# A change to a kernel

A Trainium2 kernel in raw Bass. Each change is traced through the code before it is run; then its result is given, and at the end why.

## The inputs

From the reference program:

~~~python
D_MODEL = 1024
BATCH = 1
SEQ = 128
DEPTH = 2
DEC_BATCH = 1
DEC_SEQ = 1024
PAST_LEN = 128
GRID_W = 64
N_MIXERS = 2
N_DIFF_LAYERS = (DEPTH + 1) // 2
N_GQA_LAYERS = DEPTH // 2
DIFF_HEADS = 8
DIFF_HEAD_DIM = 64
DIFF_WIDTH = DIFF_HEADS * 2 * DIFF_HEAD_DIM
GQA_HEADS = 16
GQA_KV_HEADS = 4
GQA_GROUP = GQA_HEADS // GQA_KV_HEADS
GQA_HEAD_DIM = 64
GQA_Q_WIDTH = GQA_HEADS * GQA_HEAD_DIM
GQA_KV_WIDTH = GQA_KV_HEADS * GQA_HEAD_DIM
ROPE_DIM = 64
ROPE_THETA = 10000.0
D_FF = 2816
CONV_WIDTH = 3
Q_BLOCK = 128
NORM_EPS = 1e-6
N_MOD = 6
kernel_name = "hybrid_diffattn_gqa_convffn_dit_step"
_drawn_inputs = setup_inputs
def setup_inputs(seed: int = 0) -> dict:
    key = jax.random.key(seed)
    ks = jax.random.split(key, 25)
    nrm = lambda k, shape: jax.random.normal(k, shape, jnp.float32)
    dh2 = 2 * DIFF_HEAD_DIM
    return {
        "x_prompt": nrm(ks[0], (BATCH, SEQ, D_MODEL)),
        "x_sample": nrm(ks[1], (DEC_BATCH, DEC_SEQ, D_MODEL)),
        "cache_k_diff": nrm(ks[2], (DEC_BATCH, N_DIFF_LAYERS, DIFF_HEADS, PAST_LEN, dh2)),
        "cache_v_diff": nrm(ks[3], (DEC_BATCH, N_DIFF_LAYERS, DIFF_HEADS, PAST_LEN, dh2)),
        "cache_k_gqa": nrm(ks[4], (DEC_BATCH, N_GQA_LAYERS, GQA_KV_HEADS, PAST_LEN, GQA_HEAD_DIM)),
        "cache_v_gqa": nrm(ks[5], (DEC_BATCH, N_GQA_LAYERS, GQA_KV_HEADS, PAST_LEN, GQA_HEAD_DIM)),
        "c": nrm(ks[6], (DEC_BATCH, D_MODEL)),
        "c_ctx": nrm(ks[7], (D_MODEL,)),
        "mod_w": nrm(ks[8], (DEPTH, D_MODEL, N_MOD * D_MODEL)) * D_MODEL ** -0.5,
        "mod_b": nrm(ks[9], (DEPTH, N_MOD * D_MODEL)) * 0.02,
        "norm_attn": 1.0 + 0.05 * nrm(ks[10], (DEPTH, D_MODEL)),
        "norm_ffn": 1.0 + 0.05 * nrm(ks[11], (DEPTH, D_MODEL)),
        "w_qkv_diff": nrm(ks[12], (N_DIFF_LAYERS, D_MODEL, 3 * DIFF_WIDTH)) * D_MODEL ** -0.5,
        "w_o_diff": nrm(ks[13], (N_DIFF_LAYERS, DIFF_WIDTH, D_MODEL)) * DIFF_WIDTH ** -0.5,
        "lambda_diff": 0.1 * nrm(ks[14], (N_DIFF_LAYERS, 4, DIFF_HEAD_DIM)),
        "subln_diff": 1.0 + 0.05 * nrm(ks[15], (N_DIFF_LAYERS, dh2)),
        "w_qkv_gqa": nrm(ks[16], (N_GQA_LAYERS, D_MODEL, GQA_Q_WIDTH + 2 * GQA_KV_WIDTH)) * D_MODEL ** -0.5,
        "w_o_gqa": nrm(ks[17], (N_GQA_LAYERS, GQA_Q_WIDTH, D_MODEL)) * GQA_Q_WIDTH ** -0.5,
        "q_norm_gqa": 1.0 + 0.05 * nrm(ks[18], (N_GQA_LAYERS, GQA_HEAD_DIM)),
        "k_norm_gqa": 1.0 + 0.05 * nrm(ks[19], (N_GQA_LAYERS, GQA_HEAD_DIM)),
        "w_up": nrm(ks[20], (DEPTH, D_MODEL, 2 * D_FF)) * D_MODEL ** -0.5,
        "conv_w": nrm(ks[21], (DEPTH, CONV_WIDTH, 2 * D_FF)) * CONV_WIDTH ** -0.5,
        "conv_b": nrm(ks[22], (DEPTH, 2 * D_FF)) * 0.02,
        "w_down": nrm(ks[23], (DEPTH, D_FF, D_MODEL)) * D_FF ** -0.5,
        "final_norm": 1.0 + 0.05 * nrm(ks[24], (D_MODEL,)),
    }
def setup_inputs(seed=0):
    import zlib
    import numpy as np
    out = dict(_drawn_inputs(seed))
    spreads = {}
    factors = {'cache_k_gqa': 5.487, 'cache_v_gqa': 5.064, 'q_norm_gqa': 8.0, 'conv_b': 3.801}
    for name, (base, spread) in spreads.items():
        noise = np.random.default_rng([zlib.crc32(name.encode()), seed]).standard_normal(out[name].shape)
        drawn = base * np.exp(spread * noise) if base else spread * noise
        out[name] = __import__('jax').numpy.asarray(drawn.astype(out[name].dtype))
    for name, factor in factors.items():
        out[name] = (out[name] * factor).astype(out[name].dtype)
    return out
~~~

## The kernel

This version passes the check below. Parts that the changes do not touch are left out, as marked.

~~~python
from collections import namedtuple
from contextlib import ExitStack
import numpy as np
import concourse.bass as bass
from concourse import mybir
F32 = mybir.dt.float32
F32R = mybir.dt.float32r
ALU = mybir.AluOpType
ACT = mybir.ActivationFunctionType
AX = mybir.AxisListType
P = 128
D = 1024
KC = D // P
NS = 1024
NP = 128
T = NS + NP
TT = T // P
NB = 384
NN = T // NB
# ... lines 20 to 22 left out
HEADS = 8
DH = 64
# ... lines 25 to 45 left out
class Ring:
# ... lines 47 to 49 left out
        self.before, self.per_head, self.head = before, per_head, head
        self.index = 0 if head is None else head
    def bank(self, name):
        return WORK + (self.before + self.names[name]) % 2
    def earlier(self, name):
        return self.index * (self.per_head // 2) + (self.before + self.names[name]) // 2
    def done(self, name):
        return self.index * self.per_head + self.before + self.names[name] + 1
# ... lines 58 to 61 left out
    def wait_read(self, eng, free, name):
        eng.wait_ge(*self.read(free, name))
    def read(self, free, name):
        return free[self.bank(name)], self.earlier(name) + 1
# ... lines 66 to 83 left out
def build(nc, a):
# ... lines 85 to 87 left out
    with ctx:
# ... lines 89 to 92 left out
        g.ones_v = sb("ones_v", [P, 1])
        g.ones_h = sb("ones_h", [P, 2])
        g.half = sb("half", [P, 16])
        g.par = sb("par", [P, 5 * P])
        g.mod = sb("mod", [P, 2 * NMOD, 2])
        g.sc = sb("sc", [P, KC, 32])
        g.coef = sb("coef", [P, 4, KC, 2])
# ... lines 100 to 105 stand in the diff
        g.wl = sb("wl", [P, 2, KC, P], F32R)
        g.one = sb("one", [P, 1])
        g.oh_save = nc.dram_tensor("oh_save", [HEADS, P, T], F32, kind="Internal").ap()
        g.ol_save = nc.dram_tensor("ol_save", [HEADS, P, T], F32, kind="Internal").ap()
        with ExitStack() as s:
            g.x = s.enter_context(nc.sbuf_tensor("x_a", [P, KC, T], F32))
            phase_input(g)
        for layer in range(2):
            with ExitStack() as s:
                (phase_diff_attention, phase_gqa_attention)[layer](g)
            with ExitStack() as s:
                g.x = s.enter_context(nc.sbuf_tensor(f"x_{layer}", [P, KC, T], F32))
# ... lines 118 to 142 left out
    pe.matmul(out, w_lo, m_hi, start=False, stop=False)
    return pe.matmul(out, w_hi, m_lo, start=False, stop=stop)
def linear_bank(g, pe, bank, wh, wl, n):
    for k in range(KC):
        last = product(pe, g.PS[:, bank, 0:NB], wh[:, k, :], wl[:, k, :], g.Hh[:, k, n * NB:(n + 1) * NB],
# ... lines 148 to 150 left out
def load_out_weights(g, eng, layer, m, sem):
# ... lines 152 to 154 left out
    rows = g.a.w_o_gqa[0].rearrange("(p u i d) n -> u d p i n", p=2, u=2, i=4)
    for u in range(2):
        for p in range(2):
            eng.dma_start(g.wr[u * DH:(u + 1) * DH, m % 2, 4 * p:4 * p + 4, :],
                          rows[u, :, p, :, m * P:(m + 1) * P]).then_inc(sem, 16)
def first_out_weights(g, sp, b, layer):
    load_out_weights(g, sp, layer, 0, b.wo_in0)
    load_out_weights(g, sp, layer, 1, b.wo_in1)
def first_out_weights_hi(g, act, b, layer, m):
    act.wait_ge((b.wo_in0, b.wo_in1)[m], 16 * OUT_DMAS[layer])
    act.activation(g.wh[:, m, :, :], g.wr[:, m, :, :], ACT.Copy).then_inc(b.wo_hi, 1)
def first_out_weights_lo(g, pool, b, m):
    pool.wait_ge(b.wo_hi, m + 1)
    pool.tensor_tensor(g.wl[:, m, :, :], g.wr[:, m, :, :], g.wh[:, m, :, :].bitcast(F32), ALU.subtract).then_inc(b.wo_lo, 1)
OUT_LOADS = 16 * 2 * (HEADS - 1)
def load_outputs(g, sp, b):
    for k in range(HEADS - 1):
        sp.dma_start(g.Hh[:, k, :].bitcast(F32), g.oh_save[k]).then_inc(b.o_in, 16)
        sp.dma_start(g.Hl[:, k, :].bitcast(F32), g.ol_save[k]).then_inc(b.o_in, 16)
def store_output(g, pool, b, h, p, last, y, start):
    t0, n = PAIRS[p]
# ... lines 176 to 180 left out
    else:
        hi, lo = b.yh[:, 0:n * P], b.yl[:, 0:n * P]
        pool.wait_ge(b.y_out, 16 * pieces + 16)
    pool.tensor_tensor(hi, y, g.one[:, :].to_broadcast([P, n * P]), ALU.mult).then_inc(b.y_split, 1)
    pool.wait_ge(b.y_split, pieces + start + 1)
    pool.tensor_tensor(lo, y, hi.bitcast(F32), ALU.subtract).then_inc(b.y_split, 1)
    if not last:
        pool.wait_ge(b.y_split, pieces + start + 2)
        for save, part in ((g.oh_save, hi), (g.ol_save, lo)):
            pool.dma_start(save[bass.ds(h, 1), :, cols].rearrange("o p t -> (o p) t"), part.bitcast(F32)).then_inc(b.y_out, 16)
# ... lines 191 to 204 left out
    def __init__(self, g, b, index, which, order, stat_banks, full=None):
        self.g, self.b, self.index, self.which, self.order = g, b, index, which, order
# ... lines 207 to 213 left out
        self.full = full
# ... lines 215 to 230 left out
        done = sums_before(self.order, e)
# ... lines 232 to 303 left out
def phase_input(g):
# ... lines 305 to 317 left out
    with stack, nc.Block() as block:
        @block.sync
        def _(sp):
# ... lines 321 to 339 left out
            sp.dma_start(b.lrow[:, :, :].rearrange("p a d -> p (a d)"),
                         a.lambda_diff.rearrange("l a d -> (l a d)").partition_broadcast(P)).then_inc(b.lam_in, 16)
# ... lines 342 to 352 left out
        def _(act):
# ... lines 354 to 366 left out
            for j in range(2):
                act.wait_ge(w_in[j], 16)
                act.activation(g.wh[:, j, :, :], g.wr[:, j, :, :], ACT.Copy).then_inc(b.w_hi, 1)
# ... lines 370 to 372 left out
            act.activation(b.mrow[:, :], PS[:, 2, :], ACT.Copy).then_inc(b.mod_row, 1)
# ... lines 374 to 377 left out
        def _(pool):
            pool.memset(b.rows[:, :, :], 0.0).then_inc(b.zeroed, 1)
# ... lines 380 to 392 left out
            pool.memset(g.ones_h[0:DH, 0:1], 1.0 / DH).then_inc(b.const, 1)
            pool.wait_ge(b.const, 9)
            pool.memset(g.ones_h[DH:P, 1:2], 1.0 / DH).then_inc(b.const, 1)
# ... lines 396 to 451 left out
        def _(dve):
# ... lines 453 to 466 left out
            def guard(n):
                dve.wait_ge(b.x_sq, 3 * n + 3)
                dve.tensor_scalar(b.ms[:, n, :], b.ss[:, 3 * n:3 * n + 3], 1.0 / D, EPS, ALU.mult, ALU.add).then_inc(b.ms_d, 1)
# ... lines 470 to 488 left out
def phase_trunk(g, layer):
# ... lines 490 to 510 left out
    with stack, nc.Block() as block:
        @block.sync
        def _(sp):
# ... lines 514 to 540 left out
            if nx:
# ... lines 542 to 548 left out
                sp.wait_ge(b.saved, 16 * NN)
        @block.scalar
        def _(act):
            def out_hi(m):
                act.wait_ge(w_in[m % 2], cw * (m // 2))
                act.wait_ge(b.wo_mm, WO_END[m - 2])
                act.activation(g.wh[:, m % 2, :, :], g.wr[:, m % 2, :, :], ACT.Copy).then_inc(b.w_hi, 1)
            def w_hi(i, j, fresh=False):
# ... lines 557 to 561 left out
                act.activation(g.wh[:, j % 2, :, :], g.wr[:, j % 2, :, :], ACT.Copy).then_inc(b.w_hi, 1)
# ... lines 563 to 583 left out
            def body(i, first, last):
                for j in range(4):
# ... lines 586 to 591 left out
                    act.activation(u[:, 2 + NS:2 + NS + NP], PS[:, s + 2, NS - 2 * NB:NB], ACT.Copy).then_inc(b.up_out, 1)
# ... lines 593 to 597 left out
                    if j >= 2:
# ... lines 599 to 603 left out
                        act.activation(b.ah[:, k, NS:T], b.c[:, 2 * k + 1, NS + 1:PADT], ACT.Copy).then_inc(b.a_hi, 1)
                    if j == 2:
                        act.wait_ge(b.d_in, 16 * (i + 1))
                        act.activation(b.dh[:, :, :], b.dr[:, :, :], ACT.Copy).then_inc(b.d_hi, 1)
            def next_hi(j):
                act.wait_ge(w_in[j], 3 * cw + 16 * (2 * GROUPS + 1 + j))
                act.wait_ge(b.up_mm, 4 * (GROUPS - 1) + 3 + j)
                act.activation(g.wh[:, j, :, :], g.wr[:, j, :, :], ACT.Copy).then_inc(b.w_hi, 1)
# ... lines 612 to 624 left out
        def _(pool):
# ... lines 626 to 647 left out
            def body(i, first, last):
                for j in range(4):
                    if not (last and j >= 2):
                        w_lo(i + (j + 2) // 4, (j + 2) % 4)
                    if j >= 2:
# ... lines 653 to 655 left out
                        pool.tensor_tensor(b.al[:, k, NS:T], b.c[:, 2 * k + 1, NS + 1:PADT],
                                           b.ah[:, k, NS:T].bitcast(F32), ALU.subtract).then_inc(b.a_lo, 1)
# ... lines 658 to 675 left out
        def _(pe):
# ... lines 677 to 714 left out
            def down_part(i, first_x, fresh=False, count=4):
                if first_x == 0:
                    pe.wait_ge(b.a_lo, 2 * i + 2)
                    pe.wait_ge(b.d_lo, i + 1)
                    if fresh:
                        pe.wait_ge(b.xr_d, KC * NN)
# ... lines 721 to 758 left out
        def _(dve):
            def conv(i, j, step):
# ... lines 761 to 765 left out
                if step == 0:
                    dve.wait_ge(b.up_out, 4 * i + j + 1)
                    dve.tensor_scalar(c, u[:, 0:PADT], tap(0), bias, ALU.mult, ALU.add).then_inc(b.conv, 1)
                else:
                    dve.wait_ge(b.conv, n + step)
                    dve.scalar_tensor_tensor(c, u[:, step:step + PADT], tap(step), c, ALU.mult, ALU.add).then_inc(b.conv, 1)
            def mult(i, j):
# ... lines 773 to 849 left out
def phase_final(g):
# ... lines 851 to 854 left out
    y_out = [b.y_out0, b.y_out1]
    with stack, nc.Block() as block:
        @block.tensor
        def _(pe):
            for t in range(TT):
                if t >= 4:
                    pe.wait_ge(b.y_d, t - 3)
# ... lines 862 to 868 left out
        def _(act):
            act.dma_start(b.w[:, :], a.final_norm.partition_broadcast(P)).then_inc(b.w_in, 16)
# ... lines 871 to 881 left out
        def _(dve):
            dve.wait_ge(b.w_in, 16)
            def mean(t):
                dve.wait_ge(b.sq_d, t + 1)
                dve.tensor_scalar(b.ms[:, t:t + 1], b.ss[:, t:t + 1], 1.0 / D, EPS, ALU.mult, ALU.add).then_inc(b.ms_d, 1)
            mean(0)
            for t in range(TT):
# ... lines 889 to 891 left out
                if t >= 2:
                    dve.wait_ge(y_out[t % 2], 16 * (t // 2))
                dve.scalar_tensor_tensor(two(b.y[:, t % 2, :]), tile(t), b.r[:, t:t + 1], two(b.w[:, :]), ALU.mult,
                                         ALU.mult).then_inc(b.y_d, 1)
        @block.sync
        def _(sp):
            for t in range(TT):
                sp.wait_ge(b.y_d, t + 1)
                dst = a.y_sample[0, t * P:(t + 1) * P, :] if t < QT else a.y_prompt[0, :, :]
                sp.dma_start(dst, b.y[:, t % 2, :]).then_inc(y_out[t % 2], 16)
# ... lines 902 to 933 left out
PAIRS = [(0, 2), (2, 2), (4, 2), (6, 2), (8, 1)]
# ... lines 935 to 940 left out
def phase_diff_attention(g):
# ... lines 942 to 955 left out
    free = {WORK: b.free0, WORK + 1: b.free1}
# ... lines 957 to 967 left out
        tiles = [("T", s - 1, i) for i in range(len(groups_of(s - 1)))]
        if s == STEPS - 1:
            last = tiles + [("PV", 4), ("ST", 3), ("ST", 4)] + [("W+",)] * ahead2 + [("BC", 3), ("BC", 4)]
# ... lines 971 to 987 left out
    def load_slice(eng, h, k):
        s = h + 1
        rows = a.mod_w[s // 3, k * P:(k + 1) * P, mod_columns(s)]
        eng.dma_start(b.mw[:, :, :].rearrange("p j n -> p (j n)"), rows[:, 0:1024]).then_inc(b.mw_in, 16)
        eng.dma_start(g.wr[:, 1, :, :].rearrange("p k n -> p (k n)"), rows[:, 1024:2048]).then_inc(b.mw_in, 16)
# ... lines 993 to 1003 left out
    with stack, nc.Block() as block:
        @block.sync
        def _(sp):
# ... lines 1007 to 1043 left out
            def body(h, ring, ahead, ahead2):
# ... lines 1045 to 1048 left out
                if h.index:
                    sp.wait_ge(b.full, BEFORE[h.index - 1] + USES[h.index - 1].index(("PV", 4)) + 1)
# ... lines 1051 to 1054 left out
                if not ahead:
                    sp.wait_ge(b.y_out, 32 * len(PAIRS) * (HEADS - 1) + 16)
# ... lines 1057 to 1068 left out
            sp.wait_ge(b.o_in, OUT_LOADS)
# ... lines 1070 to 1072 left out
        def _(act):
            def w_hi(h, x):
                act.wait_ge(b.w_in, 16 * (unit(h, x) - 1))
                act.activation(g.wh[:, slot(h, x), :, :], g.wr[:, 0, :, :], ACT.Copy).then_inc(b.w_hi, 1)
            def copy_out(ring, use, dst, cols, parts=1, scale=1.0):
                act.wait_ge(b.full, ring.done(use))
                src = PS[:, ring.bank(use), 0:cols]
                act.activation(dst, src.rearrange("p (n t) -> p n t", n=parts) if parts > 1 else src, ACT.Copy, scale=scale)\
                    .then_inc(free[ring.bank(use)], 1)
            def project(ring, use, x, n):
                dst, off = {"k": (b.k, PAST), "q": (b.q, 0), "v": (b.vt, 0)}[x]
                dst, scale = dst[:, off + n * NB:off + (n + 1) * NB], SCALE if x == "q" else 1.0
                if ring is None:
                    act.activation(dst, PS[:, AHEAD[use], 0:NB], ACT.Copy, scale=scale).then_inc(b.ahead, 1)
                else:
                    copy_out(ring, use, dst, NB, scale=scale)
            def softmax(h, t):
                for m in range(2):
                    e = b.e0[:, t % 2, :] if m == 0 else b.e1[:, :]
                    act.wait_ge(b.nmax, 2 * (TILES * h.index + t) + m + 1)
                    act.activation(like_banks(e, t), banks(g, m, t), ACT.Exp, bias=b.nb[:, m:m + 1],
                                   accum_out=b.l[:, m:m + 1]).then_inc(b.exp, 1)
            def outputs(ring, h, p):
# ... lines 1096 to 1098 left out
                act.wait_ge(b.full, ring.done(("PV", p)))
# ... lines 1100 to 1169 left out
        def _(pool):
# ... lines 1171 to 1181 left out
            def first(ring):
                pool.memset(b.v[:, KW // P - 1, :], 0.0).then_inc(b.v_out, 16)
                for i in range(Y0):
                    pool.memset(b.y[:, 0, i:i + 1], 0.0).then_inc(b.y_split, 1)
                pool.dma_start(b.sin[:, :], a.rope_sin).then_inc(b.y_out, 16)
# ... lines 1187 to 1203 left out
            pool.wait_ge(b.y_split, 2 * len(PAIRS) * HEADS + Y0)
        @block.tensor
        def _(pe):
            def project(ring, use, h, x, n):
# ... lines 1208 to 1210 left out
                linear_bank(g, pe, ring.bank(use), g.wh[:, slot(h, x)], g.wl[:, slot(h, x)], n).then_inc(b.full, 1)
            def do(ring, h, use):
                what, bank = use[0], ring.bank(use)
# ... lines 1214 to 1249 left out
                elif what == "PV":
                    t0, n = PAIRS[use[1]]
# ... lines 1252 to 1257 left out
                    nk = keys(t0) // P
# ... lines 1259 to 1261 left out
                elif what == "ST":
                    p = use[1]
                    ring.wait_read(pe, free, ("PV", p))
                    for i in range(PAIRS[p][1]):
                        last = pe.matmul(out[:, i:i + 1], b.sq[:, p % 2, i * P:(i + 1) * P], g.ones_v[:, :], start=True, stop=True)
                elif what == "BC":
                    p = use[1]
                    pe.wait_ge(b.r_d, len(PAIRS) * h.index + p + 1)
# ... lines 1270 to 1273 left out
            def scores_by_rows(h, t):
# ... lines 1275 to 1277 left out
                if h.index or t:
                    pe.wait_ge(b.exp, 2 * (TILES * h.index + t))
                for n, key, width in spans:
                    for x, (q, k) in enumerate(((b.nqh, b.nkh), (b.nql, b.nkh), (b.nqh, b.nkl))):
                        for m in range(2):
# ... lines 1283 to 1285 left out
                            if n == spans[-1][0] and x == 2:
                                done.then_inc(b.s_mm, 1)
# ... lines 1288 to 1308 left out
        def _(dve):
# ... lines 1310 to 1322 left out
            dve.wait_ge(b.y_out, 16)
            dve.tensor_scalar(b.wsub[:, :], g.par[:, PC_SUB:PC_SUB + 1], 1.0 - LAMBDA_INIT, None, ALU.mult).then_inc(b.sub, 1)
            dve.wait_ge(b.sub, 1)
            def maxima(h, t):
                for m in range(2):
                    dve.wait_ge(b.s_mm, 2 * (TILES * h.index + t) + m + 1)
                    dve.reduce_max(b.nb[:, m:m + 1], banks(g, m, t), AX.XY if t < QT else AX.X, negate=True).then_inc(b.nmax, 1)
            def combine(h, t):
                link = Chain(dve, b.soft, 3 * (TILES * h.index + t))
                e0, e1 = b.e0[:, t % 2, 0:keys(t)], b.e1[:, 0:keys(t)]
                dve.wait_ge(b.exp, 2 * (TILES * h.index + t) + 2)
                link(dve.reciprocal(b.rl[:, :], b.l[:, 1:2]))
                link(dve.scalar_tensor_tensor(b.c2[:, :], b.l[:, 0:1], b.rl[:, :], g.lam[:, 0:1], ALU.mult, ALU.mult))
                dve.scalar_tensor_tensor(e0, e1, b.c2[:, :], e0, ALU.mult, ALU.add).then_inc(b.prob, 1)
                link(dve.scalar_tensor_tensor(b.el[:, t:t + 1], b.l[:, 0:1], EPS, b.l[:, 0:1], ALU.mult, ALU.mult))
            def mean_square(ring, p):
                (t0, n), use = PAIRS[p], ("ST", p)
                dve.wait_ge(b.full, ring.done(use))
                dve.tensor_tensor(b.ms[:, p, 0:n], b.el[:, t0:t0 + n], PS[:, ring.bank(use), 0:n], ALU.add)\
                    .then_inc(free[ring.bank(use)], 1)
            def normalise(ring, h, p):
                n, use = PAIRS[p][1] * P, ("BC", p)
                dve.wait_ge(b.full, ring.done(use))
                dve.wait_ge(b.y_split, 2 * (len(PAIRS) * h.index + p) + Y0 - 2)
                dve.scalar_tensor_tensor(b.y[:, (h.odd + p) % 2, 0:n], b.o[:, p % 2, 0:n], b.wsub[:, :], PS[:, ring.bank(use), 0:n],
                                         ALU.mult, ALU.mult).then_inc(free[ring.bank(use)], 1)
            def accumulate(ring, h, k):
# ... lines 1350 to 1357 left out
                done.then_inc(free[ring.bank(use)], 1)
# ... lines 1359 to 1364 left out
            def body(h, ring, ahead, ahead2):
# ... lines 1366 to 1382 left out
                if h.index < SLICES:
                    dve.wait_ge(b.full, ring.done(("MT",)))
                    add_mod_bias(g, dve, h.index + 1, PS[:, ring.bank(("MT",)), :]).then_inc(free[ring.bank(("MT",))], 1)
# ... lines 1386 to 1396 left out
def broadcast_heads(g, pe, out, r):
    for m in range(2):
        last = pe.matmul(out[m * DH:(m + 1) * DH, :], r[:, m:m + 1].to_broadcast([P, DH]), g.ident[:, :], start=True, stop=True)
    return last
def load_gqa_weights(g, eng, x, slot, sem):
    w, dst = chunks(g.a.w_qkv_gqa[0]), g.wr[:, slot, :, :]
    if x[0] == "Q":
        for u in range(2):
            col = DH * x[1] + 4 * DH * (x[1] // 4) + 4 * DH * u
            eng.dma_start(dst[:, :, u * DH:(u + 1) * DH], w[:, :, col:col + DH]).then_inc(sem, 16)
# ... lines 1407 to 1410 left out
def gqa_filler(j, s):
    if s in PAIR_AT:
        return [("PV", j, PAIR_AT[s])]
    if j < HEADS - 1 and s in (0, 1, 3):
        return [("Q", j + 1, (0, 1, 3).index(s))]
# ... lines 1416 to 1420 left out
def gqa_transposes(j, s):
    return [("T", j, s - 1, m, i) for m in range(2) for i in range(len(groups_of(s - 1)))] if s else []
# ... lines 1423 to 1431 left out
def gqa_place(use):
    if use[0] == "T":
# ... lines 1434 to 1436 left out
    return "C" if use[0] == "PV" and use[2] == len(PAIRS) - 1 else "F"
class Places:
    def __init__(self, uses):
        self.index, self.prior, self.place, count = {}, {}, {}, {}
        for i, (use, place) in enumerate(uses):
            assert use not in self.index
            self.index[use], self.place[use], self.prior[use] = i, place, count.get(place, 0)
            count[place] = count.get(place, 0) + 1
    def done(self, use):
        return self.index[use] + 1
    def wait_free(self, eng, free, use):
        if self.prior[use]:
            eng.wait_ge(free[self.place[use]], self.prior[use])
    def wait_read(self, eng, free, use):
        eng.wait_ge(free[self.place[use]], self.prior[use] + 1)
    def number(self, use):
        return {"F": WORK, "C": WORK + 1}.get(self.place[use], self.place[use])
    def bank(self, g, use):
        return g.PS[:, self.number(use), :]
    def rows(self, g, use, n):
        return g.PS[:, self.number(use), 0:n * P].rearrange("p (c q) -> p c q", c=n)
def phase_gqa_attention(g):
    nc, a, PS = g.nc, g.a, g.PS
    b, stack = scope(g, "ga", {
# ... lines 1461 to 1474 stand in the diff
    ko = early[:, 2 * KW + T:2 * KW + T + 2 * P].rearrange("p (u t) -> p u t", u=2)
    ck = early[:, 2 * KW + T + 2 * P:2 * KW + T + 4 * P].rearrange("p (u t) -> p u t", u=2)
    ksq, krot = b.e[:, 0, :], b.e[:, 1, 0:NS]
    UNITS = [("K", 0), ("Q", 0), ("K", 1), ("V", 0), ("V", 1)] + [("Q", j) for j in range(1, HEADS)]
    unit = {x: i for i, x in enumerate(UNITS)}
    FIRST = [("K", 0, 2), ("Q", 0, 2), ("K", 1, 0), ("K", 1, 1), ("K", 1, 2),
             ("V", 0, 0), ("V", 0, 1), ("V", 0, 2), ("V", 1, 0), ("vt", 0, 0), ("vt", 0, 1), ("vt", 0, 2), ("V", 1, 1), ("V", 1, 2),
             ("vt", 1, 0), ("vt", 1, 1), ("vt", 1, 2)]
    AHEAD = [u for n in range(2) for u in (("K", 0, n), ("Q", 0, n))]
    AHEAD_BANK = {("K", 0, 0): 3, ("Q", 0, 0): 5, ("K", 0, 1): 4, ("Q", 0, 1): 7}
    ring = Places([(u, "FC"[i % 2]) for i, u in enumerate(FIRST)]
                  + [(u, gqa_place(u)) for j in range(HEADS) for s in range(STEPS) for u in gqa_transposes(j, s) + gqa_filler(j, s)])
    SIDE = {u: i + 1 for i, u in enumerate(["ck", "KS0", "KB0", "QS0", "KS1", "ko0", "KB1", "ko1"])}
    ROPE_END = {("K", 0): 5, ("Q", 0): 10, ("K", 1): 15}
    ROPE_END.update({("Q", j): 15 + 5 * j for j in range(1, HEADS)})
    ROPE_AT = {4: (0,), 6: (1, 2), 8: (3, 4)}
    MEAN = {("K", 0): 1, ("Q", 0): 2, ("K", 1): 3}
    MEAN.update({("Q", j): 3 + j for j in range(1, HEADS)})
    def loaded(x):
        same = [u for u in UNITS[2:unit[x] + 1] if unit[u] % 2 == unit[x] % 2]
        return 16 * sum(2 if u[0] == "Q" else 1 for u in same)
    with stack, nc.Block() as block:
        @block.sync
        def _(sp):
# ... lines 1499 to 1508 left out
            def swap_queries(j):
                if j == 0:
                    sp.wait_ge(b.ahead, len(AHEAD))
                else:
                    ring.wait_read(sp, free, ("Q", j, 1))
                ring.wait_read(sp, free, ("Q", j, 2))
                if j:
                    sp.wait_ge(b.rope, ROPE_END["Q", j - 1])
                rope_swap(sp, b.rot[:, :], b.q[:, 0:NS], b.swap)
            def new_keys(p):
                sp.wait_ge(b.ko_d, p + 1)
                for m in range(2):
                    sp.dma_start(a.new_k_gqa[0, 0, 2 * p + m], ko[:, p, m * DH:(m + 1) * DH]).then_inc(b.k_st, 16)
            def new_values(p):
# ... lines 1523 to 1528 stand in the diff
                for m in range(2):
                    sp.dma_start(ck[:, p, m * DH:(m + 1) * DH], a.cache_k_gqa[0, 0, 2 * p + m]).then_inc(b.ck_in, 16)
            sp.dma_start(b.cos[:, :], a.rope_cos).then_inc(b.tab, 16)
            swap_keys(0)
            for p in range(2):
                for m in range(2):
                    sp.dma_start(b.v[:, p, 0, m * DH:(m + 1) * DH], a.cache_v_gqa[0, 0, 2 * p + m]).then_inc(b.cv_in, 16)
            load_w(("V", 1))
            swap_queries(0)
            load_w(("Q", 1))
            new_keys(0)
            swap_keys(1)
            load_w(("Q", 2))
            new_values(0)
            new_keys(1)
            new_values(1)
# ... lines 1545 to 1555 stand in the diff
            sp.wait_ge(b.k_st, 16 * 4)
            sp.wait_ge(b.v_st, 16 * 4)
        @block.scalar
        def _(act):
            def w_hi(x):
                i = unit[x]
                act.wait_ge(w_in[i % 2], loaded(x))
                act.wait_ge(b.full, ring.done(UNITS[i - 2] + (NN - 1,)))
                act.activation(g.wh[:, i % 2, :, :], g.wr[:, i % 2, :, :], ACT.Copy).then_inc(b.w_hi, 1)
            def copy_out(use, dst, cols, parts=1):
                act.wait_ge(b.full, ring.done(use))
                src = ring.bank(g, use)[:, 0:cols]
                act.activation(dst, src.rearrange("p (n t) -> p n t", n=parts) if parts > 1 else src, ACT.Copy)\
                    .then_inc(free[ring.place[use]], 1)
            def source(use):
# ... lines 1571 to 1573 left out
                return ring.bank(g, use)[:, 0:NB], free[ring.place[use]]
            def keys_out(p, n):
# ... lines 1576 to 1580 left out
                act.activation(k[p][:, PAST + n * NB:PAST + (n + 1) * NB], src, ACT.Copy).then_inc(sem, 1)
            def queries_out(j, n):
                cols = slice(n * NB, (n + 1) * NB)
                src, sem = source(("Q", j, n))
                if j and n == 0:
                    act.wait_ge(b.rope, ROPE_END["Q", j - 1])
# ... lines 1587 to 1596 left out
            def side_out(name, dst, cols, sem):
                act.wait_ge(b.side, SIDE[name])
                act.activation(dst, PS[:, 4, cols], ACT.Copy).then_inc(sem, 1)
            def softmax(j, t):
                for m in range(2):
                    if t:
                        act.wait_ge(b.full, ring.done(("T", j, t - 1, m, len(groups_of(t - 1)) - 1)))
                    elif j:
                        act.wait_ge(b.full, ring.done(("T", j - 1, QT, m, 0)))
                    act.wait_ge(b.nmax, 2 * (TILES * j + t) + m + 1)
                    act.activation(like_banks(b.e[:, m, :], t), banks(g, m, t), ACT.Exp, bias=b.nb[:, m:m + 1],
                                   scale=b.r[:, j % 2, t, m:m + 1], accum_out=b.l[:, t % 4, m:m + 1]).then_inc(b.exp, 1)
            def filler_out(use):
                if use[0] == "Q":
                    queries_out(*use[1:])
                if use[0] == "PV":
                    j, p = use[1:]
                    n, done = PAIRS[p][1] * P, len(PAIRS) * j + p
# ... lines 1615 to 1622 stand in the diff
                queries_out(0, n)
            keys_out(0, 2)
            w_hi(("K", 1))
            for p in range(2):
                side_out("ck", k[p][:, 0:PAST], slice(p * P, (p + 1) * P), b.ck_d)
            queries_out(0, 2)
            w_hi(("V", 0))
            for n in range(NN):
# ... lines 1631 to 1636 left out
            w_hi(("Q", 1))
# ... lines 1638 to 1647 left out
            for j in range(HEADS):
                for s in range(STEPS):
# ... lines 1650 to 1654 left out
                    for use in gqa_transposes(j, s):
                        if use not in gqa_on_vector(j, s):
                            m, t, (c0, n) = use[3], use[2], groups_of(use[2])[use[4]]
                            act.wait_ge(b.full, ring.done(use))
                            act.activation(b.pt[:, m, c0:c0 + n, (t % 2) * P:(t % 2 + 1) * P], ring.rows(g, use, n), ACT.Copy)\
                                .then_inc(free[ring.place[use]], 1)
# ... lines 1661 to 1664 left out
                    if j + 2 < HEADS and s == 4:
                        w_hi(("Q", j + 2))
# ... lines 1667 to 1670 left out
        def _(pool):
# ... lines 1672 to 1684 left out
            def store(j, p):
                done = len(PAIRS) * j + p
                pool.wait_ge(b.y_d, done + 1)
                store_output(g, pool, b, j, p, j == HEADS - 1, b.y[:, done % 2, :], 0)
            pool.dma_start(b.sin[:, :], a.rope_sin).then_inc(b.y_out, 16)
# ... lines 1690 to 1708 left out
            pool.wait_ge(b.y_split, 2 * len(PAIRS) * HEADS)
        @block.tensor
        def _(pe):
# ... lines 1712 to 1722 left out
            def key_roots(p):
# ... lines 1724 to 1726 left out
                for t in range(TT):
                    last = broadcast_heads(g, pe, PS[:, 1 + t // 3, (t % 3) * P:(t % 3 + 1) * P], b.rk[:, p, t, :])
# ... lines 1729 to 1733 left out
            def value_rows(p, i):
# ... lines 1735 to 1737 left out
                for c in range(3):
                    t = 3 * i + c
                    last = pe.transpose(ring.bank(g, use)[:, c * P:(c + 1) * P], vt[p][:, t * P:(t + 1) * P], g.ident[:, :])
                last.then_inc(b.full, 1)
            def scores(j, t):
                p = j // 4
                spans = [(n, n * NB, NB) for n in range(NN)] if t < QT else [(0, NKEY, P)]
                if t == 0:
                    pe.wait_ge(b.rope, ROPE_END["Q", j])
                    if j == 4:
                        pe.wait_ge(b.rope, ROPE_END["K", 1])
                if j or t:
                    pe.wait_ge(b.exp, 2 * (TILES * j + t))
                for n, key, width in spans:
                    if t:
                        ring.wait_read(pe, free, ("T", j, t - 1, 0, n))
                    for x, (q, kk) in enumerate(((b.nqh, b.nkh), (b.nql, b.nkh), (b.nqh, b.nkl))):
                        for m in range(2):
                            r = slice(m * DH, (m + 1) * DH)
                            done = pe.matmul(PS[:, 3 * m + n, 0:width], q[r, j % 2, t * P:(t + 1) * P], kk[r, p, key:key + width],
                                             start=x == 0, stop=x == 2)
                            if n == spans[-1][0] and x == 2:
                                done.then_inc(b.s_mm, 1)
            def tile_transposes(use):
                _, j, t, m, i = use
                if i == 0:
                    pe.wait_ge(b.exp, 2 * (TILES * j + t) + m + 1)
                ring.wait_free(pe, free, use)
                c0, n = groups_of(t)[i]
                out = ring.rows(g, use, n)
                for c in range(n):
                    last = pe.transpose(out[:, c, :], b.e[:, m, (c0 + c) * P:(c0 + c + 1) * P], g.ident[:, :])
                last.then_inc(b.full, 1)
            def weighted_values(j, p):
# ... lines 1772 to 1780 stand in the diff
                for c in range(nk):
                    if nk == 1:
                        ring.wait_read(pe, free, ("T", j, t, 0, 0))
                    if c % 3 == 0:
                        ring.wait_read(pe, free, ("T", j, t, 1, c // 3))
                    for m in range(2):
                        last = pe.matmul(out[m * DH:(m + 1) * DH, 0:n * P], b.v[:, j // 4, value_chunk(t0, c), m * DH:(m + 1) * DH],
                                         b.pt[:, m, c, 0:n * P], start=c == 0, stop=c == nk - 1)
                last.then_inc(b.full, 1)
            project(("K", 0), 2)
            pe.wait_ge(b.ahead, 3)
            pe.wait_ge(b.ck_in, 16 * 4)
            for p in range(2):
                last = pe.transpose(PS[:, 4, p * P:(p + 1) * P], ck[:, p, :], g.ident[:, :])
            last.then_inc(b.side, 1)
            pe.wait_ge(b.ahead, len(AHEAD))
            project(("Q", 0), 2)
            mean_squares(PS[:, 0, 0:2 * TT], ksq, 2 * NN - 1).then_inc(b.side, 1)
            project(("K", 1), 0)
            key_roots(0)
            mean_squares(PS[:, 5, 0:2 * TT], b.sq, 2 * NN).then_inc(b.side, 1)
# ... lines 1802 to 1805 left out
            mean_squares(PS[:, 0, 0:2 * TT], ksq, 3 * NN).then_inc(b.side, 1)
# ... lines 1807 to 1817 left out
            pe.wait_ge(b.normed, 2 * NN)
# ... lines 1819 to 1822 left out
            for j in range(HEADS):
                for s in range(STEPS):
# ... lines 1825 to 1833 left out
                    for use in gqa_filler(j, s):
                        if use[0] == "Q":
                            project(use[:2], use[2])
                        elif use[0] == "QS":
                            ring.wait_free(pe, free, use)
                            mean_squares(ring.bank(g, use)[:, 0:2 * TT], b.sq, 3 * NN + NN * use[1]).then_inc(b.full, 1)
# ... lines 1840 to 1842 left out
        def _(dve):
# ... lines 1844 to 1848 left out
            def rope(x, steps):
                link = Chain(dve, b.rope, ROPE_END[x] - ROPE_STEPS + steps[0])
                i = x[1]
                for step in steps:
# ... lines 1853 to 1856 left out
                    else:
                        rotate_step(step, link, dve, b.q, b.nql[:, i % 2, :], b.nqh[:, i % 2, :], 0, T, b.cos, b.sin, b.rot[:, :])
# ... lines 1859 to 1861 left out
            def normal_keys(p):
                dve.wait_ge(b.side, SIDE[f"KB{p}"])
                for n in range(NN):
                    s = slice(PAST + n * NB, PAST + (n + 1) * NB)
                    dve.scalar_tensor_tensor(k[p][:, s], k[p][:, s], g.par[:, PC_KN:PC_KN + 1], PS[:, 1 + n, 0:NB], ALU.mult,
                                             ALU.mult).then_inc(b.normed, 1)
            def maxima(j, t):
                for m in range(2):
                    c = 2 * (TILES * j + t) + m + 1
                    dve.wait_ge(b.s_mm, c)
                    dve.reduce_max(b.nm[:, m:m + 1], banks(g, m, t), AX.XY if t < QT else AX.X, negate=True).then_inc(b.mx, 1)
                    if t == 0 and m == 0:
                        dve.wait_ge(b.r_d, MEAN["Q", j])
                    dve.wait_ge(b.mx, c)
                    dve.tensor_tensor(b.nb[:, m:m + 1], b.nm[:, m:m + 1], b.r[:, j % 2, t, m:m + 1], ALU.mult).then_inc(b.nmax, 1)
# ... lines 1877 to 1889 stand in the diff
            key_guard(0)
            normal_keys(0)
            dve.wait_ge(b.side, SIDE["QS0"])
            guard(("Q", 0), PS[:, 5, 0:2 * TT]).then_inc(b.ms_d, 1)
            dve.wait_ge(b.ck_d, 2)
            rope(("K", 0), range(ROPE_STEPS))
            key_guard(1)
            rope(("Q", 0), range(ROPE_STEPS))
# ... lines 1898 to 1900 left out
            for j in range(HEADS):
                for s in range(STEPS):
                    uses = gqa_on_vector(j, s)
                    def rows_out(use):
                        t, m, (c0, n) = use[2], use[3], groups_of(use[2])[use[4]]
                        dve.wait_ge(b.full, ring.done(use))
                        dve.tensor_copy(b.pt[:, m, c0:c0 + n, (t % 2) * P:(t % 2 + 1) * P], ring.rows(g, use, n))\
                            .then_inc(free[ring.place[use]], 1)
                    if (j, s) == (0, 1):
                        dve.wait_ge(b.k_st, 16 * 4)
                    for use in gqa_previous(j, s):
                        if use[0] == "QS":
                            dve.wait_ge(b.full, ring.done(use))
                            guard(("Q", use[1]), ring.bank(g, use)[:, 0:2 * TT]).then_inc(free[ring.place[use]], 1)
                    for use in uses:
                        rows_out(use)
                    if s in PAIR_AT:
                        sums(j, PAIR_AT[s])
                    if 0 < s < TILES:
# ... lines 1920 to 1927 stand in the diff
            divide(HEADS - 1, len(PAIRS) - 1)
INPUTS = ["x_prompt", "x_sample", "cache_k_diff", "cache_v_diff", "cache_k_gqa", "cache_v_gqa", "c", "c_ctx", "mod_w",
          "mod_b", "norm_attn", "norm_ffn", "w_qkv_diff", "w_o_diff", "lambda_diff", "subln_diff", "w_qkv_gqa",
          "w_o_gqa", "q_norm_gqa", "k_norm_gqa", "w_up", "conv_w", "conv_b", "w_down", "final_norm"]
OUTPUTS = {"y_prompt": (1, NP, D), "y_sample": (1, NS, D), "new_k_diff": (1, 1, 8, NP, P), "new_v_diff": (1, 1, 8, NP, P),
           "new_k_gqa": (1, 1, 4, NP, DH), "new_v_gqa": (1, 1, 4, NP, DH)}
def kernel(**inputs):
# ... lines 1935 to 1939 left out
    tensors = {n: nc.dram_tensor(n, v.shape, F32, kind="ExternalInput").ap() for n, v in arrays.items()}
    for n, shape in OUTPUTS.items():
        tensors[n] = nc.dram_tensor(n, shape, F32, kind="ExternalOutput").ap()
# ... lines 1943 to 1945 left out
~~~

## The check

Each version is built for the chip and then run in the instruction-level simulator with its race detector on. The run must end, and the outputs must be finite and agree with the reference within bounds. A version can fail by a data race, a semaphore race, a deadlock, NaN or inf, wrong values, a read of memory that it has not written, or a refusal by the build. The simulator fills memory that was never written with NaN and refuses most reads of bytes that still belong to an earlier tile.

## Change 1, to the kernel above

~~~diff
--- before.py
+++ after.py
@@ -100,6 +100,7 @@
         g.lam = sb("lam", [P, 4])
         g.Hh = sb("Hh", [P, KC, T], F32R)
         g.Hl = sb("Hl", [P, KC, T], F32R)
+        g.rl_rows = nc.dram_tensor("rl_rows", [2, 2, 2, P], F32, kind="Internal").ap()
         g.x_save = nc.dram_tensor("x_save", [P, KC, T], F32, kind="Internal").ap()
         g.wr = sb("wr", [P, 2, KC, P])
         g.wh = sb("wh", [P, 2, KC, P], F32R)
@@ -1461,14 +1462,13 @@
         "cos": ([P, NS], F32), "sin": ([P, NS], F32), "q": ([P, T], F32), "rot": ([P, NS], F32), "sq": ([P, T], F32),
         "nqh": ([P, 2, T], F32R), "nql": ([P, 2, T], F32R), "nkh": ([P, 2, KW], F32R), "nkl": ([P, 2, KW], F32R),
         "v": ([P, 2, KW // P, P], F32), "e": ([P, 2, NKEY], F32), "pt": ([P, 2, TT, 2 * P], F32),
-        "yb": ([P, 2, 2 * P], F32), "y": ([P, 2, 2 * P], F32), "yh": ([P, 2 * P], F32R), "yl": ([P, 2 * P], F32R),
+        "yb": ([P, 2 * P], F32), "rb": ([P, 2, 2 * P], F32), "y": ([P, 2, 2 * P], F32), "yh": ([P, 2 * P], F32R), "yl": ([P, 2 * P], F32R),
         "nm": ([P, 2], F32), "nb": ([P, 2], F32), "l": ([P, 4, 2], F32), "rl": ([P, 2, 2], F32), "wq": ([P, 1], F32),
         "ms": ([P, TT, 2], F32), "rk": ([P, 2, TT, 2], F32), "r": ([P, 2, TT, 2], F32)},
         "tab w_in0 w_in1 w_hi w_lo free0 free1 full free2 free3 free4 ahead side sq_d ck_in ck_d cv_in ko_d v_st k_st ms_d r_d normed kswap swap rope"
-        " s_mm mx nmax exp rl_d pv_out y_d y_split y_out wq_d wo_in0 wo_in1 wo_hi wo_lo o_in")
+        " s_mm mx nmax exp rl_d rl_out rl_in pv_out y_d y_split y_out wq_d wo_in0 wo_in1 wo_hi wo_lo o_in")
     free = {"F": b.free0, "C": b.free1, 0: b.free2, 1: b.free3, 2: b.free4}
     w_in = [b.w_in0, b.w_in1]
-    BC0 = 2 * P
     early = b.pt[:, :, :, :].rearrange("p m c q -> p (m c q)")
     k = [early[:, p * KW:(p + 1) * KW] for p in range(2)]
     vt = [early[:, 2 * KW:2 * KW + T], early[:, 0:T]]
@@ -1523,6 +1523,20 @@
                 ring.wait_read(sp, free, ("vt", p, 2))
                 for m in range(2):
                     sp.dma_start(a.new_v_gqa[0, 0, 2 * p + m], b.v[:, p, KW // P - 1, m * DH:(m + 1) * DH]).then_inc(b.v_st, 16)
+            def spread_sums(j, p):
+                n, done = PAIRS[p][1], len(PAIRS) * j + p
+                sp.wait_ge(b.rl_d, done + 1)
+                if done >= 2:
+                    sp.wait_ge(b.rl_in, 32 * (done - 1))
+                rows = g.rl_rows[done % 2]
+                sp.dma_start(rows.rearrange("m i q -> q (m i)"), b.rl[:, :, :].rearrange("p m i -> p (m i)"),
+                             allow_slow_non_contiguous=True).then_inc(b.rl_out, 16)
+                if done >= 2:
+                    sp.wait_ge(b.y_d, done - 1)
+                sp.wait_ge(b.rl_out, 16 * done + 16)
+                for m in range(2):
+                    sp.dma_start(b.rb[m * DH:(m + 1) * DH, done % 2, 0:n * P],
+                                 rows[m, 0:n].rearrange("i q -> (i q)").partition_broadcast(DH)).then_inc(b.rl_in, 16)
             load_w(("K", 1))
             load_w(("V", 0))
             for p in range(2):
@@ -1545,11 +1559,15 @@
             for j in range(HEADS):
                 if j + 3 < HEADS:
                     load_w(("Q", j + 3))
+                spread_sums(j, 0)
                 if j + 1 < HEADS:
                     swap_queries(j + 1)
-            sp.wait_ge(b.w_lo, len(UNITS) - 2)
-            sp.wait_ge(b.full, ring.done(("Q", HEADS - 1, NN - 1)))
-            first_out_weights(g, sp, b, 1)
+                for p in range(1, len(PAIRS)):
+                    if (j, p) == (HEADS - 1, 1):
+                        sp.wait_ge(b.w_lo, len(UNITS) - 2)
+                        sp.wait_ge(b.full, ring.done(("Q", HEADS - 1, NN - 1)))
+                        first_out_weights(g, sp, b, 1)
+                    spread_sums(j, p)
             sp.wait_ge(b.y_out, 32 * len(PAIRS) * (HEADS - 1) + 16)
             load_outputs(g, sp, b)
             sp.wait_ge(b.o_in, OUT_LOADS)
@@ -1615,8 +1633,7 @@
                     act.wait_ge(b.full, ring.done(use))
                     if done:
                         act.wait_ge(b.y_d, done)
-                    act.activation(b.yb[:, :, 0:n], ring.bank(g, use).rearrange("p (a t) -> p a t", a=2)[:, :, 0:n],
-                                   ACT.Copy).then_inc(free[ring.place[use]], 1)
+                    act.activation(b.yb[:, 0:n], ring.bank(g, use)[:, 0:n], ACT.Copy).then_inc(free[ring.place[use]], 1)
             act.wait_ge(b.wq_d, 1)
             for n in range(2):
                 keys_out(0, n)
@@ -1772,9 +1789,6 @@
                 use, (t0, n) = ("PV", j, p), PAIRS[p]
                 out = ring.bank(g, use)
                 ring.wait_free(pe, free, use)
-                pe.wait_ge(b.rl_d, len(PAIRS) * j + p + 1)
-                for i in range(n):
-                    broadcast_heads(g, pe, out[:, BC0 + i * P:BC0 + (i + 1) * P], b.rl[:, i, :])
                 if p == 0 and j % 4 == 0:
                     pe.wait_ge(b.cv_in, 16 * 4)
                 t, nk = t0 + n - 1, keys(t0) // P
@@ -1877,13 +1891,16 @@
             def sums(j, p):
                 t0, n = PAIRS[p]
                 dve.wait_ge(b.exp, 2 * (TILES * j + t0 + n))
-                dve.reciprocal(b.rl[:, 0:n, :], b.l[:, t0 % 4:t0 % 4 + n, :]).then_inc(b.rl_d, 1)
+                if j or p:
+                    dve.wait_ge(b.rl_out, 16 * (len(PAIRS) * j + p))
+                dve.reciprocal(b.rl[:, :, 0:n], b.l[:, t0 % 4:t0 % 4 + n, :].rearrange("p i m -> p m i")).then_inc(b.rl_d, 1)
             def divide(j, p):
                 n, done = PAIRS[p][1] * P, len(PAIRS) * j + p
                 ring.wait_read(dve, free, ("PV", j, p))
+                dve.wait_ge(b.rl_in, 32 * (done + 1))
                 if done >= 2:
                     dve.wait_ge(b.y_split, 2 * (done - 1))
-                dve.tensor_tensor(b.y[:, done % 2, 0:n], b.yb[:, 0, 0:n], b.yb[:, 1, 0:n], ALU.mult).then_inc(b.y_d, 1)
+                dve.tensor_tensor(b.y[:, done % 2, 0:n], b.yb[:, 0:n], b.rb[:, done % 2, 0:n], ALU.mult).then_inc(b.y_d, 1)
             dve.tensor_scalar(b.wq[:, :], g.par[:, PC_QN:PC_QN + 1], SCALE, None, ALU.mult).then_inc(b.wq_d, 1)
             dve.wait_ge(b.tab, 16)
             dve.wait_ge(b.y_out, 16)
@@ -1920,8 +1937,10 @@
                         maxima(j, s)
                     if s == TILES and j + 1 < HEADS:
                         maxima(j + 1, 0)
+                    if s == 1 and j:
+                        divide(j - 1, len(PAIRS) - 1)
                     for use in gqa_previous(j, s):
-                        if use[0] == "PV":
+                        if use[0] == "PV" and s:
                             divide(*use[1:])
                     if j + 1 < HEADS and s in ROPE_AT:
                         rope(("Q", j + 1), ROPE_AT[s])
~~~

### Trace

1. The hunks in order.
- `build`: adds DRAM `g.rl_rows` [2, 2, 2, P].
- Scope: `yb` shrinks to [P, 256], `rb` [P, 2, 256] is new, semaphores `rl_out` and `rl_in` are new, `BC0` goes.
- Sync: `spread_sums(j, p)` stores `rl` to DRAM and loads it back, broadcast over 64 partitions, into `rb[:, done % 2]`.
- Sync loop: `spread_sums(j, 0)` comes before `swap_queries(j + 1)`, the rest after it. The output weight loads sit before pair 1 of the last head.
- Scalar: copies only `n` columns of the PV bank to `yb`.
- Tensor: loses the `rl_d` wait and `broadcast_heads`.
- Vector: `sums` waits on `rl_out` and writes `rl` as (m, i). `divide` waits on `rl_in` and reads `rb`. The last pair's divide moves from s = 0 to s = 1 of the next head.

2. Layout and values. `reciprocal` writes `b.rl[:, :, 0:n]` from `l` rearranged to "p m i", so both shapes are [128, 2, n]. The store writes `rows` viewed as `q (m i)`. Its strides are m 256, i 128, q 1, so (m i) merges with step 128 and count 4. The load takes `rows[m, 0:n]` as n*128 contiguous values into partitions 64m to 64m+63. PV writes head m's numerators to `out[m * DH:(m + 1) * DH]`, so `yb * rb` divides row group m by its own sum. Values close.

3. Does the store read unwritten bytes when n = 1? Pair 4 writes only i = 0 while the store sends all four columns. Pair 0 has n = 2 and wrote every column first, so i = 1 holds pair 3's value, and the load takes `rows[m, 0:1]`. Closed.

4. Reuse of `rl`: `sums` waits `rl_out >= 16 * done`. Only store done-1 can be outstanding then, because store `done` needs this very `rl_d`. That count is unambiguous. The sync queue's own wait, `16 * done + 16`, covers every store issued. Both close.

5. Reuse of DRAM rows and `rb`. Store `done` rewrites the half read by loads done-2, after `rl_in >= 32 * (done - 1)`. Load `done` rewrites the half of `rb` read by divide done-2, after `y_d >= done - 1`. The targets are right if the `rl_in` counts are unambiguous, which needs the order on Vector.

6. Step numbers. There are nine tiles, and `gqa_transposes(j, s)` handles tile s-1, so tile 7 is transposed at s = 8 and tile 8 at s = 9. PV 3 covers tiles 6 and 7 and waits for tile 7's transposed rows, so it cannot precede s = 8. PV 4 needs tile 8, so it is at s = 9. `PAIR_AT` holds one pair per step, so PV 3 is at 8. The table is left out, but these dependences fix both entries. Within a step Vector does `sums(j, PAIR_AT[s])`, then `maxima`, then the divides of `gqa_previous(j, s)`. The one-step lag shows in the final `divide(HEADS - 1, len(PAIRS) - 1)` after the loop and in the removed s = 0 case.

7. Walk of head 0.
- Pair 0: sums at s = 2, divide at 3.
- Pair 1: sums at 4, divide at 5.
- Pair 2: sums at 6, divide at 7.
- Pair 3: sums at 8, divide at 9.
- Pair 4: sums at 9, before divide 3 in that same step; divide at s = 1 of head 1, before sums of pair 5 at s = 2.

For pairs 1, 2, 3 and 5, the earlier divide has passed its `rl_in` wait before the next `rl_d` rises, so only one pair's loads are in flight. For pair 4, `rl_d` rises before divide 3.

8. Can loads of pairs 3 and 4 be in flight together on `rl_in`? For done = 4 the sync queue waits:
- `rl_d >= 5`, given by sums 4 at s = 9, ahead of divide 3.
- `rl_in >= 96`, which covers loads 0 to 2.
- `y_d >= 3`, given by divides 0 to 2.
- `rl_out >= 80`, which covers the five stores.

The first three do not cover load 3, issued after `rl_out >= 64` and incrementing `rl_in` from 96 towards 128. Load 4 may then be issued and add up to 32 more. Vector's divide 3 waits `rl_in >= 128`. Were one DMA of pair 3 short of its full 16 with increments of pair 4 arriving, 128 could be reached by a mixture.

9. Does issue order on one queue rescue this? Load 3 precedes store 4 on sync, and store 4 is complete before load 4 is issued. The Trainium skill's DMA page says completion is not FIFO per issuing engine, and that two DMAs in flight sharing a semaphore can pass an intermediate wait before the earlier one has landed. If store 4 uses fewer engines than load 3, its completion therefore proves nothing about load 3 on the others. Nor does Vector's wait inside sums 4, `rl_out >= 64`: it concerns store 3 only. In that case the suspicion stands, and recurs at pair 4 of each head (done = 9: divide 8 waits 288). The printed code elsewhere separates such streams, with `w_in0`/`w_in1`, `wo_in0`/`wo_in1` and `y_out0`/`y_out1` chosen by parity.

10. The sync wait `rl_in >= 96` at done = 4: divide 2 at s = 7 passed that value before sums 4, with only pair 2's loads then issued. This particular wait is sound.

11. Deadlock. Pair 5's spread waits `y_d >= 4`, given by divide 3 at s = 9 of head 0. `swap_queries(j + 1)` follows spread (j, 0), which is released by sums at s = 2. It needs the query copies of s = 0, 1 and 3. Spread (j, 1) needs sums at s = 4, which precedes the rope step in that step. `divide(j - 1, 4)` at s = 1 needs spread (j-1, 4), issued before head j's work. In the last head, the moved output weight waits concern projections issued during head 6. No cycle appears.

12. `yb` is single, and Scalar waits `y_d >= done` before rewriting it. The later divide 4 still precedes PV 0 of the next head. PV free counts are unchanged. Removing PE's `rl_d` wait is safe, since PE no longer reads `rl`; its `pt` waits remain. Pool's store waits `y_d`, and `y_split >= 2 * (done - 1)` still guards `y`.

13. Legality and space. `rl_rows` is reached only by DMA. `rb` starts at partitions 0 and 64. The divide's two inputs both start at partition 0. Net growth is 1 KiB per partition, and the total cannot be formed. The 4-byte scattered store carries `allow_slow_non_contiguous=True`; 512 elements are far below the descriptor limit.

14. Ranking. The only fault found is the shared `rl_in`, if completion of store 4 does not cover load 3: divide 3's wait for 128 could then be met by increments of load 4 in place of load 3. It would be an ordering fault rather than a certain wrong value, since load 3 usually lands first. A race detector should object to the ambiguous wait, and the unordered read of `rb` would follow from it. The forecast is a semaphore race, with a pass possible if the detector accepts the actual schedule.

Verdict before the run: it fails with a semaphore race (chance of passing: 22 in 100).

### Result

The version failed with a data race.

~~~text
RaceCondition: Single-core race (core 0)
READ(ga_pt) without proper synchronization with prior op WRITE(ga_pt) which is DVE instruction #1505, but this READ is only synchronized with DVE instructions through #1504.
Prior Instruction I-20715 : DVE TensorCopy wait:S[ga_full]>=68 out=[dt.float32@ga_pt_set+896:[[4608, 128], [256, 3], [1, 128]]] in=[dt.float32@psum_set+512:[[4096, 128], [1, 384]]]  update:S[ga_free3]++1
Current Instruction I-16552 :  PE Matmult wait:S[ga_free0]>=24 out=[dt.float32@psum_set+3072:[[4096, 64], [1, 256]]] in=[dt.float32@ga_pt_set+768:[[4608, 128], [1, 256]], dt.float32@ga_v_set+384:[[2560, 128], [1, 64]]] start_tensor_calc=False stop_tensor_calc=False tile_size=(128, 64) tile_position=(0, 0) 
~~~

## Trying a fix

DVE's prior copy wrote `b.pt[:, 0, 3:6]`, odd half (+896), from bank 1; PE's matmul reads chunk 3 of plane 0 (+768). PE's `free0 >= 24` likely counts only `("T", 0, 7, 1, 1)`. `weighted_values` waits on plane 1; plane 0 only when `nk == 1`. Elsewhere `scores(j, t + 1)` covers plane 0, but `scores(j, 8)` has one span and waits only for group 0 of tile 7. The removed `rl_d` wait covered group 1, since `sums` follows `rows_out`; step 12 missed this. PV must wait for both planes per group: its reads need precisely those copies. Separately, step 8's `rl_in` mixture remains a suspicion: divide 3's wait does not precede load 4. To be safe, `spread_sums` can await all earlier loads.

~~~diff
--- before.py
+++ after.py
@@ -1527,6 +1527,6 @@
                 n, done = PAIRS[p][1], len(PAIRS) * j + p
                 sp.wait_ge(b.rl_d, done + 1)
-                if done >= 2:
-                    sp.wait_ge(b.rl_in, 32 * (done - 1))
+                if done:
+                    sp.wait_ge(b.rl_in, 32 * done)
                 rows = g.rl_rows[done % 2]
                 sp.dma_start(rows.rearrange("m i q -> q (m i)"), b.rl[:, :, :].rearrange("p m i -> p (m i)"),
@@ -1794,8 +1794,7 @@
                 t, nk = t0 + n - 1, keys(t0) // P
                 for c in range(nk):
-                    if nk == 1:
-                        ring.wait_read(pe, free, ("T", j, t, 0, 0))
                     if c % 3 == 0:
-                        ring.wait_read(pe, free, ("T", j, t, 1, c // 3))
+                        for m in range(2):
+                            ring.wait_read(pe, free, ("T", j, t, m, c // 3))
                     for m in range(2):
                         last = pe.matmul(out[m * DH:(m + 1) * DH, 0:n * P], b.v[:, j // 4, value_chunk(t0, c), m * DH:(m + 1) * DH],
~~~

Each PV group now waits for the copies of both planes, whichever engine made them, and tile 8 keeps its plane 0 wait. Those copies preceded the removed `rl_d` signal or were already awaited, so no cycle is added. Waiting for `32 * done` orders each pair's loads after all earlier ones. No space is added. The remaining risk is another ordering that `rl_d` supplied to left-out lines. Chance of passing: 82 in 100.

The patched version passed the check.

It was not run on a chip. The plane 0 waits cure the reported race. No run tested the `rl_in` hunk alone, and its wait before the store also gives up overlap of that store with the previous pair's loads; directly before the loads would do. Whether `rl_d` covered group 2 as well is not shown: `gqa_on_vector` is left out. That `scores(j, t + 1)` covers plane 0 for the other pairs rests on the order in PE's left-out lines 1825 to 1833. No run shows the `rl_in` mixture, and the steps behind it are inferred, since `PAIR_AT` and `gqa_previous` are left out.

## Why change 1 failed

The rule is from the message and the Trainium skill's overview: engines order only through semaphores. Before change 1, `pe.wait_ge(b.rl_d, ...)` protected the PV reads of plane 0 that DVE had copied. A chip could multiply stale `pt` too.

For `rl_in`, an increment that a wait did not count is safe only when ordered after that wait or after the counted increments. Step 8's load 4 had the latter order: it is issued after the full count of store 4, which follows load 3 on the sync queue and uses every engine that load 3 used.

The trace in hindsight. Step 12 went wrong: "Removing PE's `rl_d` wait is safe, since PE no longer reads `rl`; its `pt` waits remain." It took the wait to guard only the operand it is named after, and did not list which `pt` waits remain, although `b.pt[:, m, c, 0:n * P]` is read for both m. The printed order of `rows_out(use)` before `sums(j, PAIR_AT[s])` on DVE was the clue.

Steps 8 and 9 suspected a hazard of the kind that the Trainium skill's DMA page describes, two DMAs in flight on one semaphore. Step 9's "proves nothing about load 3" does not hold here: by that page a completion increment lands only after every earlier write of its DMA engine, so the full count of store 4 covers load 3, since store 4 uses every engine that load 3 used. Neither run reported that hazard, and step 14 wrongly took it for the only fault. The layout in step 2 stands.

To carry over. When a change removes a cross-engine wait, list every earlier access that it ordered, reads as well as writes, including those that the signalling engine had itself waited for. Check that each one that a later instruction still depends on is ordered by another path.
